# Final layer norm of the last two output tiles, their stores, and the pacing of GpSimd weight splits

A Trainium2 kernel in raw Bass, reviewed for correctness before it was run.

## The reference

~~~python
import math
import jax, jax.numpy as jnp
from jax import lax
import numpy as np
D_MODEL = 1024
BATCH = 1
SEQ = 1024
DEPTH = 2
N_MEM = 256
HEAD_DIM = 64
N_DIL_HEADS = 12
DIL_WIDTH = N_DIL_HEADS * HEAD_DIM
DIL_PATTERNS = ((128, 1), (512, 4), (2048, 16))
BLOCK = 128
N_SGU_GROUPS = 12
SGU_GROUP_DIM = 64
SGU_WIDTH = N_SGU_GROUPS * SGU_GROUP_DIM
CHUNK = 128
N_MEM_HEADS = 4
MEM_WIDTH = N_MEM_HEADS * HEAD_DIM
MIX_WIDTH = DIL_WIDTH + MEM_WIDTH
D_FF = ((-(-8 * D_MODEL // 3) + 255) // 256) * 256
DN_ALPHA = (2 * DEPTH) ** 0.25
DN_BETA = (8 * DEPTH) ** -0.25
N_A = (DEPTH + 1) // 2
N_B = DEPTH // 2
IN_A = 3 * DIL_WIDTH + MEM_WIDTH
IN_B = 2 * SGU_WIDTH + MEM_WIDTH
LN_EPS = 1e-5
kernel_name = "hybrid_dilated_gmlp_memory_deepnorm"
def layer_norm(x, g, b):
    xf = x.astype(jnp.float32)
    mu = xf.mean(-1, keepdims=True)
    var = jnp.square(xf - mu).mean(-1, keepdims=True)
    y = (xf - mu) * lax.rsqrt(var + LN_EPS)
    return (y * g.astype(jnp.float32) + b.astype(jnp.float32)).astype(x.dtype)
def alibi_slopes(n):
    return jnp.exp2(-8.0 * (jnp.arange(n, dtype=jnp.float32) + 1.0) / n)
def band_pattern(q, k, v, slopes, window, dil):
    B, S, H, Dh = q.shape
    steps_max = window // dil
    L = S // dil
    n_blk = -(-L // BLOCK)
    Lp = n_blk * BLOCK
    def sub(t):
        return t.reshape(B, L, dil, H, Dh)
    qs = jnp.pad(sub(q), ((0, 0), (0, Lp - L), (0, 0), (0, 0), (0, 0)))
    qs = qs.reshape(B, n_blk, BLOCK, dil, H, Dh)
    def banded_keys(t):
        tp = jnp.pad(sub(t), ((0, 0), (BLOCK, Lp - L), (0, 0), (0, 0), (0, 0)))
        prev = tp[:, :Lp].reshape(B, n_blk, BLOCK, dil, H, Dh)
        cur = tp[:, BLOCK:].reshape(B, n_blk, BLOCK, dil, H, Dh)
        return jnp.concatenate([prev, cur], axis=2)
    kb = banded_keys(k)
    vb = banded_keys(v)
    s = jnp.einsum('bnqrhd,bnkrhd->bnrhqk', qs, kb).astype(jnp.float32) * (Dh ** -0.5)
    qi = jnp.arange(BLOCK)[:, None]
    ki = jnp.arange(2 * BLOCK)[None, :]
    steps = qi + BLOCK - ki
    key_idx = (jnp.arange(n_blk) * BLOCK)[:, None, None] - BLOCK + ki[None]
    valid = (steps >= 0) & (steps <= steps_max) & (key_idx >= 0)
    bias = -slopes[:, None, None] * (steps * dil).astype(jnp.float32)[None]
    s = s + bias[None, None, None]
    s = jnp.where(valid[None, :, None, None], s, -jnp.inf)
    m = s.max(-1, keepdims=True)
    p = jnp.exp(s - m)
    den = p.sum(-1)
    lse = m[..., 0] + jnp.log(den)
    o = jnp.einsum('bnrhqk,bnkrhd->bnqrhd', p.astype(v.dtype), vb)
    o = o / jnp.moveaxis(den, -1, 2)[..., None].astype(o.dtype)
    o = o.reshape(B, Lp, dil, H, Dh)[:, :L].reshape(B, S, H, Dh)
    lse = jnp.moveaxis(lse, -1, 2).reshape(B, Lp, dil, H)[:, :L].reshape(B, S, H)
    return o, lse
def dilated_attention(q, k, v):
    slopes = alibi_slopes(q.shape[2])
    outs, lses = [], []
    for window, dil in DIL_PATTERNS:
        o, lse = band_pattern(q, k, v, slopes, window, dil)
        outs.append(o)
        lses.append(lse)
    w = jax.nn.softmax(jnp.stack(lses, 0), axis=0).astype(q.dtype)
    return jnp.einsum('pbsh,pbshd->bshd', w, jnp.stack(outs, 0))
def causal_chunk_sgu(u, v, ln_g, ln_b, w_s, b_s):
    B, S, _ = v.shape
    v = layer_norm(v, ln_g, ln_b)
    vc = v.reshape(B, S // CHUNK, CHUNK, N_SGU_GROUPS, SGU_GROUP_DIM)
    ws = w_s * jnp.tril(jnp.ones((CHUNK, CHUNK), w_s.dtype))
    mixed = jnp.einsum('gts,bnsgc->bntgc', ws, vc) + b_s.T[None, None, :, :, None]
    return u * mixed.reshape(B, S, SGU_WIDTH)
def memory_attention(qm, mk, mv):
    s = jnp.einsum('bshd,bmhd->bhsm', qm, mk).astype(jnp.float32) * (HEAD_DIM ** -0.5)
    p = jax.nn.softmax(s, axis=-1).astype(mv.dtype)
    return jnp.einsum('bhsm,bmhd->bshd', p, mv)
def setup_inputs(seed: int = 0) -> dict:
    key = jax.random.key(seed)
    ks = jax.random.split(key, 18)
    f32 = jnp.float32
    D = D_MODEL
    def nrm(k, shape, scale):
        return jax.random.normal(k, shape, f32) * scale
    return {
        "x": nrm(ks[0], (BATCH, SEQ, D), 1.0),
        "mem": nrm(ks[1], (BATCH, N_MEM, D), 1.0),
        "a_w_in": nrm(ks[2], (N_A, D, IN_A), D ** -0.5),
        "b_w_in": nrm(ks[3], (N_B, D, IN_B), D ** -0.5),
        "sgu_ln_g": 1.0 + nrm(ks[4], (N_B, SGU_WIDTH), 0.02),
        "sgu_ln_b": nrm(ks[5], (N_B, SGU_WIDTH), 0.02),
        "sgu_w_s": nrm(ks[6], (N_B, N_SGU_GROUPS, CHUNK, CHUNK), CHUNK ** -0.5),
        "sgu_b_s": 1.0 + nrm(ks[7], (N_B, N_SGU_GROUPS, CHUNK), 0.02),
        "w_mem_kv": nrm(ks[8], (DEPTH, D, 2 * MEM_WIDTH), D ** -0.5),
        "w_out": nrm(ks[9], (DEPTH, MIX_WIDTH, D), DN_BETA * MIX_WIDTH ** -0.5),
        "ln_mix_g": 1.0 + nrm(ks[10], (DEPTH, D), 0.02),
        "ln_mix_b": nrm(ks[11], (DEPTH, D), 0.02),
        "w_gate": nrm(ks[12], (DEPTH, D, D_FF), D ** -0.5),
        "w_up": nrm(ks[13], (DEPTH, D, D_FF), D ** -0.5),
        "w_down": nrm(ks[14], (DEPTH, D_FF, D), DN_BETA * D_FF ** -0.5),
        "ln_ffn_g": 1.0 + nrm(ks[15], (DEPTH, D), 0.02),
        "ln_ffn_b": nrm(ks[16], (DEPTH, D), 0.02),
    }
def reference(x, mem, a_w_in, b_w_in, sgu_ln_g, sgu_ln_b, sgu_w_s, sgu_b_s, w_mem_kv, w_out,
              ln_mix_g, ln_mix_b, w_gate, w_up, w_down, ln_ffn_g, ln_ffn_b):
    B, S, _ = x.shape
    for i in range(DEPTH):
        j = i // 2
        mk, mv = jnp.split(mem @ w_mem_kv[i], 2, axis=-1)
        mk = mk.reshape(B, N_MEM, N_MEM_HEADS, HEAD_DIM)
        mv = mv.reshape(B, N_MEM, N_MEM_HEADS, HEAD_DIM)
        if i % 2 == 0:
            h = x @ a_w_in[j]
            q, k, v, qm = jnp.split(h, [DIL_WIDTH, 2 * DIL_WIDTH, 3 * DIL_WIDTH], axis=-1)
            hs = (B, S, N_DIL_HEADS, HEAD_DIM)
            mix = dilated_attention(q.reshape(hs), k.reshape(hs), v.reshape(hs)).reshape(B, S, DIL_WIDTH)
        else:
            h = x @ b_w_in[j]
            u, v, qm = jnp.split(h, [SGU_WIDTH, 2 * SGU_WIDTH], axis=-1)
            mix = causal_chunk_sgu(jax.nn.gelu(u), jax.nn.gelu(v), sgu_ln_g[j], sgu_ln_b[j],
                                   sgu_w_s[j], sgu_b_s[j])
        mo = memory_attention(qm.reshape(B, S, N_MEM_HEADS, HEAD_DIM), mk, mv).reshape(B, S, MEM_WIDTH)
        y = jnp.concatenate([mix, mo], axis=-1) @ w_out[i]
        x = layer_norm(DN_ALPHA * x + y, ln_mix_g[i], ln_mix_b[i])
        f = (jax.nn.silu(x @ w_gate[i]) * (x @ w_up[i])) @ w_down[i]
        x = layer_norm(DN_ALPHA * x + f, ln_ffn_g[i], ln_ffn_b[i])
    return x
_drawn_inputs = setup_inputs
def setup_inputs(seed=0):
    import zlib
    import numpy as np
    out = dict(_drawn_inputs(seed))
    spreads = {}
    factors = {}
    for name, (base, spread) in spreads.items():
        noise = np.random.default_rng([zlib.crc32(name.encode()), seed]).standard_normal(out[name].shape)
        drawn = base * np.exp(spread * noise) if base else spread * noise
        out[name] = __import__('jax').numpy.asarray(drawn.astype(out[name].dtype))
    for name, factor in factors.items():
        out[name] = (out[name] * factor).astype(out[name].dtype)
    return out
~~~

## The kernel before

This version passed the check below.

Parts that the change does not touch are left out, as marked.

~~~python
import numpy as np
import concourse.bass as bass
import concourse.mybir as mybir
F32 = mybir.dt.float32
F32R = mybir.dt.float32r
ALU = mybir.AluOpType
ACT = mybir.ActivationFunctionType
P = 128
S = 1024
D = 1024
M = 256
HD = 64
NT = S // P
KT = D // P
DIL_W = 768
MEM_W = 256
NDP = DIL_W // P
NMP = MEM_W // P
FF = 2816
NG = DIL_W // HD
NF = FF // P
NS = NF - 4
NCONV = 2
LAST = NS + 1
ALPHA = float((2 * 2) ** 0.25)
EPS = 1e-5
PATTERNS = ((128, 1), (512, 4), (2048, 16))
UNIT = 1024
WS = 6
RS = 2
QSCALE = HD ** -0.5
U_MEM = (0, 44)
U_DIL = 6
U_V, U_U = 50, 57
U_OUT = (24, 63)
U_FFN = (32, 71)
U_END = 83
KB = 1024
A_XTH, A_XTL, A_XR = 0, 32 * KB, 64 * KB
A_WH, A_WL, A_RAW = 96 * KB, 120 * KB, 144 * KB
A_MV, A_MO, A_X = 152 * KB, 176 * KB, 184 * KB
A_SMALL = 206 * KB
# ... lines 43 to 50 left out
def build(nc, a, out):
# ... lines 52 to 55 left out
    def sem(name):
        if name not in sems:
            sems[name] = nc.alloc_semaphore(name)
# ... lines 59 to 61 left out
    XR = at("XR", [P, NT, D], F32, A_XR)
# ... lines 63 to 69 left out
    RB = at("RB", [P, 2, 2, HD], F32, A_WL + 19 * KB + 512)
# ... lines 71 to 75 left out
    MO = at("MO", [P, NMP, S], F32, A_MO)
# ... lines 77 to 100 left out
    B = at("B", [P, 2, S], F32, A_X + 12 * KB)
# ... lines 102 to 109 left out
    V = at("V", [P, DIL_W // M, NT, M], F32, A_MV)
# ... lines 111 to 119 left out
    RING = (A_MO, A_MO + 4 * KB, A_X + 14 * KB, A_X + 18 * KB)
# ... lines 121 to 151 left out
    ps = nc.alloc_psum_tensor("ps", [P, 8 * 512], F32)
# ... lines 153 to 171 left out
    VUNITS = [50, 51, 53, 54, 55, 56]
# ... lines 173 to 229 left out
    PAIRS = [("mem", 0), ("mem", 1)] + [("dil", p) for p in range(NDP)] + [("mem", 2), ("mem", 3)]
    STREAMS = (range(0, 8), range(8, 10))
    SU = 2
    RECIP_AT = 3
# ... lines 234 to 260 left out
    ITEMS = [sum(len(items(kind_of(x))) for x in range(g)) for g in range(len(PAIRS) + 1)]
    UNITS = [sum(n_units(kind_of(x), n) for x in range(g) for n in range(16)) for g in range(len(PAIRS) + 1)]
    KV = [sum(nh(kind_of(x)) for x in range(g)) for g in range(len(PAIRS) + 1)]
# ... lines 264 to 271 left out
    def probs_of(g, n, c0, c1):
        G = 16 * g + n
# ... lines 274 to 307 left out
    VFILLS = [("vp", 0, 0), ("q", 9, 1)] + [("vp", n, 0) for n in range(1, NT)]
    GROUPS = [(what, g, h) for g in range(8) for h in range(2) for what in "qkv"
              if what == "q" or h < nh(kind_of(g))]
    OPENING = {("k", 0, 0): 6, ("v", 0, 0): 3, ("q", 0, 1): 7}
    LATE = [("q", 9, 0)] + VFILLS
    BANK1 = {("q", 8, 0): 0, ("k", 8, 0): 1, ("v", 8, 0): 2, ("q", 8, 1): 2, ("v", 9, 0): 7, ("k", 9, 0): 7,
             **{x: 3 - n % 2 for n, x in enumerate(LATE)}}
    BEFORE = {("q", 8, 1): ("v", 8, 0), ("k", 9, 0): ("v", 9, 0), ("vp", 0, 0): ("q", 8, 1),
# ... lines 316 to 344 left out
    TAIL_FILLS = {0: 5, 1: 6, 2: 7}
    BESIDE = {-12: (0, range(1)), -6: (0, range(1, 2)), -3: (1, range(1)), -1: (1, range(1, 2))}
# ... lines 347 to 379 left out
    LEAD = {"mem": 2, "dil": 1}
# ... lines 381 to 458 left out
    def scores_pe(pe, g, n):
# ... lines 460 to 466 left out
        for h in range(n_units(kind, n)):
# ... lines 468 to 471 left out
            K = bf.K(g, hd, h)[:, 0:nb]
# ... lines 473 to 489 left out
    def pv_pe(pe, g, i):
# ... lines 491 to 494 left out
        C = 4 * g + c
# ... lines 496 to 506 left out
        for k in range(2):
            V = bf.Vs[:, v_slot(g, lo + k), hd, :]
# ... lines 509 to 513 left out
    def recip_pe(pe, g, c):
        C = 4 * g + c
# ... lines 516 to 611 left out
    def rden_act(act, g, c):
        C = 4 * g + c
# ... lines 614 to 618 left out
    def o_copy_act(act, g, c):
        C = 4 * g + c
# ... lines 621 to 644 left out
    def q_dve(dve, g, h):
        bf = buf(g)
        cs = slice(h * 512, h * 512 + 512)
        for hd in range(2):
            dve.wait_ge(*at_("q_high", 2 * rank(g, "q", h) + hd + 1))
            nc.vector.scalar_tensor_tensor(bf.Ql[hd][own(hd), cs], bank(proj_bank(g, "q", h))[own(hd), :], QSCALE,
                                           bf.Qh[own(hd), hd, cs].bitcast(F32), ALU.mult,
                                           ALU.subtract).then_inc(at_("q_low"), 1)
    def k_dve(dve, g, h):
        n = proj_cols(g, "k")
        for hd in range(2):
            K = buf(g).K(g, hd, h)
            dve.wait_ge(*at_("k_high", 2 * rank(g, "k", h) + hd + 1))
            nc.vector.tensor_tensor(K[other(hd), 0:n], bank(proj_bank(g, "k", h), n)[own(hd), :],
                                    K[own(hd), 0:n].bitcast(F32), ALU.subtract).then_inc(at_("k_low"), 1)
    def v_dve(dve, g, h):
        m = proj_cols(g, "v") // P
# ... lines 662 to 692 left out
    def pt_low_dve(dve, g, i):
# ... lines 694 to 697 left out
        nc.vector.tensor_tensor(PTl[:, b:b + n, :], bank(4 + gi % 2, n * P).rearrange("p (k q) -> p k q", q=P),
                                PTh[:, b:b + n, :].bitcast(F32), ALU.subtract).then_inc(at_("pt_low"), 1)
    def rden_dve(dve, g, c):
        C = 4 * g + c
        dve.wait_ge(*at_("probs", 16 * g + 4 * c + 4))
        if C >= 1:
            dve.wait_ge(*at_("rden", C))
        nc.vector.reciprocal(rden[:, 0:4], den[:, 4 * c:4 * c + 4]).then_inc(at_("inverse"), 1)
    def halves_dve(dve, g, c):
        C = 4 * g + c
# ... lines 708 to 714 left out
    def mix_dve(dve, g, c):
        C = 4 * g + c
# ... lines 717 to 720 left out
        dve.wait_ge(*at_("rden_turned", C + 1))
        nc.vector.tensor_tensor(dst, bank(6 + C % 2, 256), Os[:, :], ALU.mult).then_inc(at_("mixed"), 1)
    def out_dve(dve, t):
        if t % 2 == 0:
# ... lines 725 to 757 left out
    def turn_pe(pe, g, t, src, nk=KT, bb=0):
        if t >= 2:
            pe.wait_ge(*g("xt_low", t - 1))
        b = bb + 2 * (t % 2)
        for k in range(nk):
# ... lines 763 to 772 left out
    def turn_dve(dve, g, t, nk=KT, bb=0, high=XTh, low=XTl):
        dve.wait_ge(*g("xt_high", t + 1))
        nc.vector.tensor_tensor(low[:, 0:nk, t * P:(t + 1) * P], turned(t, nk, bb),
                                high[:, 0:nk, t * P:(t + 1) * P].bitcast(F32), ALU.subtract).then_inc(g("xt_low"), 1)
    def acc_bank(g, c, n):
        if isinstance(c, int) and c == 0 and n < 4 and g in go:
            return n if g is go[1] else (2, 3, 0, 1)[n]
        return 4 + n % 4
    def acc_pe(pe, g, c, u, lhs, rhs, ready, after=None, tiles=range(NT), halves=range(2)):
        pe.wait_ge(split_done, u + 2)
        for t in tiles:
# ... lines 784 to 796 left out
    def acc_dve(dve, g, c, t, scaled=None, halves=range(2)):
        for h in halves:
# ... lines 799 to 801 left out
            if scaled:
                nc.vector.scalar_tensor_tensor(x, x, scaled, bank(acc_bank(g, c, n)), ALU.mult,
                                               ALU.add).then_inc(g("added"), 1)
            else:
                nc.vector.tensor_tensor(x, x, bank(4 + n % 4), ALU.add).then_inc(g("added"), 1)
    def row_bank(g, j):
        if j < KT and g is gf[0]:
# ... lines 809 to 812 left out
    def row_turn(pe, g, j, c):
        h, k = j // KT, j % KT
        if k == 0:
            pe.wait_ge(*g("normed", 4 * h + 4))
        if j == KT or (j == 0 and g is gf[0]):
            pe.wait_ge(*g("added", c * 16 + 8 * (h + 1 if g is gf[0] else 2) + g.credit))
# ... lines 819 to 833 left out
    def row_act(act, g, j):
# ... lines 835 to 837 left out
        if j >= 3:
            act.wait_ge(*g("xt_low", j - 2))
        k = j % KT
        nc.scalar.activation(fbuf[:, j % 3, :], bank(row_bank(g, j)[0]), ACT.Identity, bias=gcol[:, 1, k:k + 1],
                             scale=gcol[:, 0, k:k + 1]).then_inc(g("affine"), 1)
        if j % 2:
            nc.scalar.activation(xt_unit(XTh, j), bank(row_bank(g, j)[0]), ACT.Identity, bias=gcol[:, 1, k:k + 1],
                                 scale=gcol[:, 0, k:k + 1]).then_inc(g("odd_high"), 1)
    def row_dve(dve, g, j):
        k = j % KT
        if j % 2 == 0:
            dve.wait_ge(*g("affine", j + 1))
            nc.vector.tensor_scalar(xt_unit(XTh, j), bank(row_bank(g, j)[0]), gcol[:, 0, k:k + 1], gcol[:, 1, k:k + 1],
                                    ALU.mult, ALU.add).then_inc(g("even_high"), 1)
        dve.wait_ge(*row_read(g, j))
        nc.vector.tensor_tensor(xt_unit(XTl, j), fbuf[:, j % 3, :], xt_unit(XTh, j).bitcast(F32),
                                ALU.subtract).then_inc(g("xt_low"), 1)
    DVE_GAIN, DVE_SHIFT = (6, 7), (1, 3, 5, 6, 7)
    def shifted(g, t):
        if g is gf[1] and t in DVE_SHIFT:
            return sem("final_dve"), DVE_SHIFT.index(t) + 1
        n = t if g is not gf[1] else sum(q not in DVE_SHIFT for q in range(t))
        return g("shifted", n + 1)
    def stats_dve(dve, g, c, t, halves=range(2)):
        for h in halves:
            dve.wait_ge(*g("added", c * 16 + 2 * t + h + 1 + g.credit))
            nc.vector.bn_stats(st[:, t, h, :], XR[:, t, h * 512:(h + 1) * 512]).then_inc(g("partial"), 1)
        if 1 not in halves:
            return
        dve.wait_ge(*g("partial", 2 * t + 2))
        nc.vector.bn_aggr(mv[:, t, :], st[:, t, 0:2, :].rearrange("p a b -> p (a b)")).then_inc(g("stats"), 1)
    def rstd_dve(dve, g, t):
        dve.wait_ge(*g("root", t + 1))
        nc.vector.reciprocal(rstd[:, t:t + 1], rstd[:, t:t + 1]).then_inc(g("inverse"), 1)
        dve.wait_ge(*g("inverse", t + 1))
        nc.vector.tensor_scalar(nmr[:, t:t + 1], mv[:, t, 0:1], rstd[:, t:t + 1], -1.0, ALU.mult,
                                ALU.mult).then_inc(g("rstd"), 1)
    def norm_dve(dve, g, c, tiles):
        for t in tiles:
            acc_dve(dve, g, c, t, halves=range(1))
            stats_dve(dve, g, c, t, halves=range(1))
            acc_dve(dve, g, c, t, halves=range(1, 2))
            if t > tiles[0]:
                rstd_dve(dve, g, t - 1)
            stats_dve(dve, g, c, t, halves=range(1, 2))
        rstd_dve(dve, g, tiles[-1])
    def out_norm_dve(dve, g, c):
        norm_dve(dve, g, c, range(5))
        acc_dve(dve, g, c, 5)
        for j in range(2):
            row_dve(dve, g, j)
        acc_dve(dve, g, c, 6)
        for j in range(2, 4):
            row_dve(dve, g, j)
        stats_dve(dve, g, c, 5)
        acc_dve(dve, g, c, 7)
        rstd_dve(dve, g, 5)
        for j in range(4, KT):
            row_dve(dve, g, j)
        stats_dve(dve, g, c, 6)
        stats_dve(dve, g, c, 7)
        rstd_dve(dve, g, 6)
        rstd_dve(dve, g, 7)
    def final_dve(dve, q):
        g = gf[1]
        if q in DVE_GAIN:
            dve.wait_ge(*g("normed", q + 1))
            nc.vector.tensor_tensor(XR[:, q, :], XR[:, q, :], gb[:, 0, :], ALU.mult).then_inc(sem("final_gain"), 1)
            dve.wait_ge(sem("final_gain"), DVE_GAIN.index(q) + 1)
        elif q in DVE_SHIFT:
            dve.wait_ge(*g("gained", q + 1))
        if q in DVE_SHIFT:
            nc.vector.tensor_tensor(XR[:, q, :], XR[:, q, :], gb[:, 1, :], ALU.add).then_inc(sem("final_dve"), 1)
    def root_act(act, g, t):
        act.wait_ge(*g("stats", t + 1))
        nc.scalar.activation(rstd[:, t:t + 1], mv[:, t, 1:2], ACT.Sqrt, bias=eps[:, 0:1]).then_inc(g("root"), 1)
    def normalise_act(act, g, t):
        act.wait_ge(*g("rstd", t + 1))
        nc.scalar.activation(XR[:, t, :], XR[:, t, :], ACT.Identity, bias=nmr[:, t:t + 1],
                             scale=rstd[:, t:t + 1]).then_inc(g("normed"), 1)
    def norm_act(act, g, tiles):
        for t in tiles:
            if t > tiles[0]:
                normalise_act(act, g, t - 1)
            root_act(act, g, t)
        normalise_act(act, g, tiles[-1])
    def out_norm_act(act, g):
        norm_act(act, g, range(5))
# ... lines 926 to 928 left out
        for j in range(4, 6):
            row_act(act, g, j)
        normalise_act(act, g, 5)
        for j in range(6, KT):
            row_act(act, g, j)
        root_act(act, g, 6)
        root_act(act, g, 7)
        normalise_act(act, g, 6)
        normalise_act(act, g, 7)
    def norm_pool(pool, g, tiles, done=0, last=False):
        pool.wait_ge(*g("gb_landed", 32))
        gain, shift = (g_mem[:, 0, :], b_mem[:, 0, :]) if g is gf[0] else (gb[:, 0, :], gb[:, 1, :])
        for n, t in enumerate(tiles, done):
            if last:
                pool.wait_ge(*g("normed", t + 1))
                if t in DVE_GAIN:
                    continue
            else:
                pool.wait_ge(*g("row_turned", KT * (t // 4 + 1)))
            nc.gpsimd.tensor_tensor(XR[:, t, :], XR[:, t, :], gain, ALU.mult).then_inc(g("gained"), 1)
            if last and t in DVE_SHIFT:
                continue
            pool.wait_ge(*g("gained", n + 1))
            nc.gpsimd.tensor_tensor(XR[:, t, :], XR[:, t, :], shift, ALU.add).then_inc(g("shifted"), 1)
    def gains_pool(pool, g):
        pool.wait_ge(*g("gb_landed", 32))
        for t in range(NT):
            nc.gpsimd.tensor_tensor(XR[:, t, :], XR[:, t, :], gb[:, 0, :], ALU.mult).then_inc(g("gained"), 1)
    def shifts_pool(pool, L):
        pool.wait_ge(*go[L]("gb_scaled", 1))
        for t in range(NT):
            pool.wait_ge(*gf[L]("added", 2 * t + 2 + gf[L].credit))
            nc.gpsimd.tensor_tensor(XR[:, t, :], XR[:, t, :], gb[:, 1, :], ALU.add).then_inc(go[L]("shifted"), 1)
    def load_cols(eng, g, gain, shift):
        with nc.allow_non_contiguous_dma(reason="1024 gains and shifts, once"):
# ... lines 964 to 977 left out
    NORM = {"row_turned": 2 * KT, "affine": 2 * KT, "odd_high": KT, "even_high": KT, "xt_low": 2 * KT, "stats": NT, "root": NT, "partial": 2 * NT, "inverse": NT,
            "rstd": NT, "normed": NT, "gained": NT, "shifted": NT, "gb_landed": 32,
            "col_landed": 32, "gb_scaled": 1}
    OUT = {**NORM, "product": 16 * KT // 2, "added": 16 * KT // 2}
    MUL = {"prod": 7 * NS, "low": 7 * NS, "high": 7 * NS, "sum": 4 * NS, "tmp": 3 * NS, "comb": 3 * NS,
# ... lines 983 to 985 left out
    FFN = {**NORM, "product": 16 * (LAST + 1), "added": 16 * (LAST + 1),
# ... lines 987 to 992 left out
    def ffn_slots(L):
        return [slot_of(U_FFN[L] + j) for j in range(6)]
    def ffn_pe(pe, L, c, first, last):
        g = gf[L]
        sl = ffn_slots(L)
# ... lines 998 to 1000 left out
        def ready(t):
            if t % 4 == 0:
                pe.wait_ge(*g("hid_low", c * 4 + 2 * (t // 4) + 2 + 2))
        def products(tiles, after=None):
            acc_pe(pe, g, LAST if last else 0, u + 4,
                   lambda k, t: (hidh[:, k, t * P:(t + 1) * P], hidl[:, k, t * P:(t + 1) * P]), down, ready, after, tiles)
        def halves(units):
            for k in range(2):
                pe.wait_ge(*g("hid_low", c * 4 + 3 + k + 2))
                for n in units:
                    t, h = n // 2, n % 2
                    if k == 0:
                        pe.wait_ge(*g("added", LAST * 16 + n - 3 + g.credit))
                    mm = three(bank(4 + n % 4), hidh[:, k, t * P:(t + 1) * P], hidl[:, k, t * P:(t + 1) * P],
                               down[k][0][:, h * 512:(h + 1) * 512], down[k][1][:, h * 512:(h + 1) * 512],
# ... lines 1016 to 1018 left out
        if first:
            pe.wait_ge(split_done, u + 2)
            for k in range(KT):
                if k in (3, 4):
                    row_turn(pe, go[L], 3 + k, None)
                pe.wait_ge(*go[L]("xt_low", k + 1))
                for j, name in enumerate(("gate", "up")):
                    mm = three(bank(j), *wtile(sl[j], k), XTh[:, k, 0:512], XTl[:, k, 0:512], k == 0, k == KT - 1)
# ... lines 1027 to 1029 left out
        for i in range(start, 4):
# ... lines 1031 to 1036 left out
            if first and i == 2:
                for k in range(KT):
                    pe.wait_ge(*go[L]("xt_low", KT + k + 1))
                    for j, name in enumerate(("gate", "up")):
                        mm = three(bank(j), *wtile(sl[j], k), XTh[:, k, 512:1024], XTl[:, k, 512:1024], k == 0, k == KT - 1)
# ... lines 1042 to 1057 left out
        if last and L == 0:
            pe.wait_ge(*g("gated", c * 4 + 2 + 1 + 2))
            pe.wait_ge(*g("xt_low", KT))
            proj_pe(pe, "q", 8, 0, 0, KT)
            products(range(4, NT), after_last)
# ... lines 1063 to 1069 left out
    def turn_memory_pe(pe, t):
# ... lines 1071 to 1073 left out
        else:
            pe.wait_ge(*gf[0]("added", 16 * (LAST + 1) - 2 + gf[0].credit))
        turn_pe(pe, gm[1], t, columns(memraw[:, 1 - t, :]), bb=1 + t)
    def ffn_silu(act, L, c, i):
# ... lines 1078 to 1086 left out
    def ffn_gated(dve, L, c, i):
# ... lines 1088 to 1091 left out
        nc.vector.tensor_tensor(hid[:, i % 2, :], silu[:, i % 2, :], bank(2 * (i % 2) + 1),
                                ALU.mult).then_inc(g("gated"), 1)
    def ffn_low(dve, L, c, i):
        g = gf[L]
        h, m = i // 2, i % 2
        dve.wait_ge(*g("hid_high", c * 4 + i + 1))
        nc.vector.tensor_tensor(hidl[:, m, h * 512:(h + 1) * 512], hid[:, i % 2, :],
                                hidh[:, m, h * 512:(h + 1) * 512].bitcast(F32),
                                ALU.subtract).then_inc(g("hid_low"), 1)
    T_JOBS = [(3, 2, 0), (3, 3, 1), (3, 0, 2), (3, 1, 3), (2, 2, 0), (2, 3, 1), (2, 0, 2), (2, 1, 3),
              (4, 2, 0), (4, 3, 1), (1, 2, 0), (1, 3, 1), (1, 0, 0), (1, 1, 1), (4, 0, 2), (4, 1, 3)]
    W_HIGH = {1: 1, 2: 2, 4: 3, 3: 4, 5: 5, 6: 6, 7: 7}
    W_LOW = {1: 1, 2: 2, 4: 3, 3: 4, 5: 5, 6: 6, 7: 7}
# ... lines 1105 to 1137 left out
    def t_dve(dve, L, j):
# ... lines 1139 to 1141 left out
        if n == 4:
            nc.vector.scalar_tensor_tensor(low, bank(b), -1.0, high.bitcast(F32), ALU.mult,
                                           ALU.subtract).then_inc(gs[L]("t_low"), 1)
        else:
            nc.vector.tensor_tensor(low, bank(b), high.bitcast(F32), ALU.subtract).then_inc(gs[L]("t_low"), 1)
    R_BANK = (1, 0, 2, 3)
    def r_pe(pe, L, k):
# ... lines 1149 to 1158 left out
    def r_dve(dve, L, k):
        high, low = right(1)(k)
        dve.wait_ge(*gs[L]("r_high", k + 1))
        nc.vector.tensor_tensor(low, bank(R_BANK[k]), high.bitcast(F32), ALU.subtract).then_inc(gs[L]("r_low"), 1)
    def mul_prod(pe, L, b, w, n, start=False):
        r = (w - 1) % 4
        for k in range(KT // 2):
# ... lines 1166 to 1170 left out
    def mul_down_pe(pe, L, s, units):
        for n in units:
# ... lines 1173 to 1180 left out
            mm.then_inc(gf[L]("product"), 1)
    def mul_pe(pe, L, s, first=False):
        g = gs[L]
        def down(a, b):
# ... lines 1185 to 1441 left out
    MIX_AT = {4: (0, 1, 2, 3), 5: (4, 5), 6: (6, 7), 7: (8, 9), 8: (10, 11)}
# ... lines 1443 to 1481 left out
    def sgu_act(act):
        act.wait_ge(*at_("raw_copied", NT))
        nc.scalar.activation(V[:, 0, :, :], V[:, 0, :, :], ACT.Gelu_apprx_tanh).then_inc(gvp("gelu"), 1)
        for n in range(NT, 3 * NT):
# ... lines 1486 to 1498 left out
            if n >= 2 * NT and n % 4 == 3:
                t0 = n % NT - 3
                act.wait_ge(*gsg("stats", t0 + 4))
                nc.scalar.activation(rstd[:, t0:t0 + 4], mv[:, t0:t0 + 4, 1], ACT.Sqrt,
                                     bias=eps[:, 0:1]).then_inc(gsg("root"), 1)
        def gelu(n):
            act.wait_ge(*gup("product", n + 1))
# ... lines 1506 to 1508 left out
        act.wait_ge(*gsg("nmr", 1))
        act.wait_ge(*gsg("normed", 4))
        for q in range(4, NT):
            nc.scalar.activation(value_rows(q), value_rows(q), ACT.Identity, bias=nmr[:, q:q + 1],
                                 scale=rstd[:, q:q + 1]).then_inc(gsg("normed"), 1)
        gelu(0)
        gelu(1)
# ... lines 1516 to 1540 left out
    def sgu_dve(dve):
        for n in range(3 * NT):
# ... lines 1543 to 1545 left out
            if n == 16:
                dve.wait_ge(*gsg("ws_high", 1))
                nc.vector.tensor_tensor(WSl[:, :, :], ps[:, 2048:2048 + NG * P].rearrange("p (g t) -> p g t", t=P),
                                        WSh[:, :, :].bitcast(F32), ALU.subtract).then_inc(gsg("ws_low"), 1)
            if j == 2:
                dve.wait_ge(*gsg("partial", n + 1))
                nc.vector.bn_aggr(mv[:, t, :], st[:, t, :, :].rearrange("p a b -> p (a b)")).then_inc(gsg("stats"), 1)
                if t % 4 == 3:
                    t0 = t - 3
                    dve.wait_ge(*gsg("root", t // 4 + 1))
                    nc.vector.reciprocal(rstd[:, t0:t0 + 4], rstd[:, t0:t0 + 4]).then_inc(gsg("rstd"), 1)
                    dve.wait_ge(*gsg("rstd", t // 4 + 1))
                    dve.wait_ge(*gsg("gb_landed", 32))
                    if t0:
                        nc.vector.scalar_tensor_tensor(nmr[:, t0:t0 + 4], mv[:, t0:t0 + 4, 0], -1.0, rstd[:, t0:t0 + 4],
                                                       ALU.mult, ALU.mult).then_inc(gsg("nmr"), 1)
                    for q in range(t0, t0 + 4):
                        if t0 == 0:
                            nc.vector.tensor_scalar(value_rows(q), value_rows(q), mv[:, q, 0:1], rstd[:, q:q + 1],
                                                    ALU.subtract, ALU.mult).then_inc(gsg("normed"), 1)
                        dve.wait_ge(*gsg("normed", q + 1))
                        nc.vector.tensor_tensor(value_rows(q), value_rows(q), over(0), ALU.mult).then_inc(gsg("gained"), 1)
                        if t0:
                            dve.wait_ge(*gsg("gained", q + 1))
                            nc.vector.tensor_tensor(value_rows(q), value_rows(q), over(1),
                                                    ALU.add).then_inc(gsg("shifted_late"), 1)
        dve.wait_ge(*gsg("bs_landed", 16))
        def gate(i):
            dve.wait_ge(*gsg("spatial", i + 1))
            nc.vector.tensor_scalar(head(i), bank(4 + i % 4).rearrange("p (t c) -> p t c", c=HD),
                                    bst[:, i:i + 1], None, ALU.add).then_inc(gsg("gate"), 1)
        def gated(n):
            dve.wait_ge(*gup("gelu", n + 1))
            dve.wait_ge(*gsg("gate", 4 * (n // NT) + 4))
            nc.vector.tensor_tensor(channels(n), channels(n), ub[:, n % 2, :], ALU.mult).then_inc(gup("gated"), 1)
        for n in sorted(MIX_AT):
            for i in MIX_AT[n]:
                dve.wait_ge(*gsg("v_high", i + 1))
                nc.vector.tensor_tensor(VSl[:, i % 2, :, :], head(i),
                                        VSh[:, i % 2, :, :].bitcast(F32), ALU.subtract).then_inc(gsg("v_low"), 1)
                if n == 4 and i:
                    gate(i - 1)
# ... lines 1588 to 1595 left out
        def turn(t):
# ... lines 1597 to 1599 left out
            nc.vector.tensor_tensor(XTl[:, 6:8, ts], MO[:, :, ts], XTh[:, 6:8, ts].bitcast(F32),
                                    ALU.subtract).then_inc(gup("mo_low"), 1)
        for n in range(5, 3 * NT):
            gated(n)
# ... lines 1604 to 1611 left out
    def sgu_pool(pool):
        for t in range(NT // 2):
            pool.wait_ge(*gsg("gained", t + 1))
            nc.gpsimd.tensor_tensor(value_rows(t), value_rows(t), over(1), ALU.add).then_inc(gsg("shifted"), 1)
    X_FROM = [0, 1, 2, 4, 6, 8]
    def x_banks(t):
        return 4 if t >= 6 else 2 * (t % 2)
    X_PARTS = len(X_FROM) - 1
    MIX_ORDER = [0, 1, 2, 3, 4, 6, 7, 5]
# ... lines 1621 to 1623 left out
    def _(sp):
# ... lines 1625 to 1631 left out
        def second_units():
# ... lines 1633 to 1639 left out
            load(sp, VUNITS[0], cols(w[1], wv))
            sp.wait_ge(*gf[0]("xt_low", 2 * KT))
            load_row(sp, gf[0], a["ln_ffn_g"][0], g_mem[:, 0, :])
            load(sp, VUNITS[1], cols(w[1], wv + P))
# ... lines 1644 to 1697 left out
            sp.wait_ge(*g("low", 7 * NS))
            chunk(1, NF - 2)
        mem_units()
        for p in range(NDP):
            for j in range(3):
                load(sp, U_DIL + 3 * p + j, cols(w[0], j * DIL_W + p * P))
                if j == 1 and p:
                    load_bias(p - 1)
        out_units(0)
        ffn_units(0)
        second_units()
        for j in range(6):
            load(sp, U_U + j, cols(w[1], j * P))
        out_units(1)
        ffn_units(1)
        for t in range(NT):
            sp.wait_ge(*shifted(gf[1], t))
            sp.dma_start(out[0, t * P:(t + 1) * P, :], XR[:, t, :]).then_inc(sem("stored"), 16)
        sp.wait_ge(sem("stored"), 16 * NT)
    @block.gpsimd
    def _(pool):
        nc.gpsimd.memset(zcol[:, :], 0.0).then_inc(sem("zcol_set"), 1)
        pool.wait_ge(sem("zcol_set"), 1)
        def mix_pool(pool, i):
            if i == 0:
                pool.wait_ge(*at_("v_proj", KV[8]))
                pool.wait_ge(*at_("mixed", 28))
            j = MIX_ORDER[i]
            if j == KT - 1:
                pool.wait_ge(sem("last_low"), 1)
            src = mixT[:, j, :] if j < NDP else MO[:, j - NDP, :]
            nc.gpsimd.tensor_tensor(XTh[:, j, :], src, zcol[:, 0:1].to_broadcast([P, S]), ALU.add
                                    ).then_inc(sem("mix_high"), 1)
            pool.wait_ge(sem("mix_high"), i + 1)
            nc.gpsimd.tensor_tensor(XTl[:, j, :], src, XTh[:, j, :].bitcast(F32), ALU.subtract
                                    ).then_inc(sem("mix_low"), 1)
        attention_over = at_("mixed", 32)
        for u in range(U_FFN[0]):
            if u == U_OUT[0] + 3:
                for i in range(KT - 1):
                    mix_pool(pool, i)
            split(pool, u, attention_over if U_OUT[0] + 3 <= u < U_OUT[0] + 6 else None)
        def ffn_units(L):
            for j in range(6):
                split(pool, U_FFN[L] + j, dst=(Wdh[j - 4][:, :], Wdl[j - 4][:, :]) if j >= 4 else None)
            pool.wait_ge(*go[L]("xt_low", 2 * KT))
            gains_pool(pool, go[L])
            mul_sums_pool(pool, L, 0)
            low_pool(pool, L, 0, 4)
            low_pool(pool, L, 0, 3)
            shifts_pool(pool, L)
            mul_pool(pool, L, 0, first=True)
            with pool.Fori(1, NS - 1) as s:
                mul_pool(pool, L, s)
            mul_pool(pool, L, NS - 1, last=True)
            down_pool(pool, L, NS - 1)
            for j in range(6):
                split(pool, U_FFN[L] + 6 + j, gs[L]("prod", 7 * (NS - 1) + (3, 3, 5, 5, 6, 6)[j]))
        ffn_units(0)
        for u in range(44, 48):
            split(pool, u)
        nc.gpsimd.memset(Buf1.Ql[0][:, :].bitcast(F32), 0.0).then_inc(at_("cleared_again"), 1)
        pool.wait_ge(*gm[1]("xt_turned", 1))
        nc.gpsimd.memset(Buf1.Ql[1][:, :].bitcast(F32), 0.0).then_inc(at_("cleared_again"), 1)
        for u in (48, 49):
            split(pool, u)
        pool.wait_ge(*gf[0]("xt_low", 2 * KT))
        for u in range(VUNITS[0], 53):
            split(pool, u)
        norm_pool(pool, gf[0], range(4))
        split(pool, VUNITS[2])
        norm_pool(pool, gf[0], range(4, NT), 4)
        split(pool, VUNITS[3], at_("pv", ITEMS[10]))
        for j in range(4, 6):
            split(pool, VUNITS[j], at_("mixed", 40))
        sgu_start(pool)
        for u in range(U_U, U_U + 4):
            split(pool, u)
        sgu_pool(pool)
        pool.wait_ge(*gsg("v_low", NG))
        for u in range(U_U + 4, U_FFN[1]):
            split(pool, u)
        ffn_units(1)
        norm_pool(pool, gf[1], range(NT), last=True)
    @block.tensor
    def _(pe):
        pe.wait_ge(sem("const_landed"), 16)
        def turn_x(t):
            if t in X_FROM:
                pe.wait_ge(sem(f"x_landed{X_FROM.index(t)}"), 16)
            turn_pe(pe, gi, t, columns(XR[:, t, :]), bb=x_banks(t))
        def ready_first(g, i):
            if (g, i) == (0, 0):
                pe.wait_ge(*gi("xt_low", NT))
        for t in range(2):
            pe.wait_ge(sem(f"mem_tile{t}"), 16)
            turn_pe(pe, gm[0], t, columns(memraw[:, t, :]), bb=4)
        turn_x(0)
        pe.wait_ge(*gm[0]("xt_low", 1))
        turn_x(1)
        pe.wait_ge(*gm[0]("xt_low", 2))
        proj_pe(pe, "k", 0, 0, 0, KT)
        for t in range(2, 6):
            turn_x(t)
        proj_pe(pe, "q", 0, 0, 0, KT)
        pe.wait_ge(*gi("xt_low", 6))
        turn_x(6)
        pe.wait_ge(*at_("k_low", 2))
        turn_x(7)
        proj_pe(pe, "v", 0, 0, 0, 3)
        for L in range(2):
            if L == 0:
                attention_pe(pe, 0, ready_first)
            else:
# ... lines 1812 to 1817 left out
                proj_pe(pe, "q", 9, 0, 6, KT)
                pe.wait_ge(*gm[1]("xt_low", 2))
                for j in (KT + 2, KT + 3):
                    row_turn(pe, gf[0], j, LAST)
# ... lines 1822 to 1844 left out
    def _(act):
# ... lines 1846 to 1863 left out
        for L in range(2):
# ... lines 1865 to 1872 left out
            out_norm_act(act, go[L])
            act.wait_ge(*go[L]("gb_landed", 32))
            nc.scalar.activation(gb[:, 1, :], gb[:, 1, :], ACT.Copy, scale=ALPHA).then_inc(go[L]("gb_scaled"), 1)
            ffn_first(lambda j: row_act(act, go[L], j), lambda i: ffn_silu(act, L, 0, i), lambda i: ffn_high(act, L, 0, i))
            act.wait_ge(*go[L]("xt_low", 2 * KT))
            nc.scalar.activation(plus[:, :], ident[:, :], ACT.Copy).then_inc(gs[L]("signs"), 1)
            nc.scalar.activation(minus[:, :], ident[:, :], ACT.Copy, scale=-1.0).then_inc(gs[L]("signs"), 1)
# ... lines 1880 to 1889 left out
            mul_last_act(act, L)
            act.wait_ge(*gf[L]("product", 16 * LAST))
            if L == 0:
                act.wait_ge(sem("mix_low"), KT - 1)
# ... lines 1894 to 1911 left out
            if L == 0:
                act.wait_ge(*gf[0]("hid_low", 4 * NCONV + 2))
                load_row(act, gf[0], a["ln_ffn_b"][0], b_mem[:, 0, :])
                q_act(act, 8, 0)
                norm_act(act, gf[0], range(4, NT - 1))
                act.wait_ge(*gf[0]("product", 16 * (LAST + 1)))
                turn_act(act, gm[1], 0, bb=1, high=memTh)
                root_act(act, gf[0], NT - 1)
                normalise_act(act, gf[0], NT - 1)
                turn_act(act, gm[1], 1, bb=2, high=memTh)
                for j in range(KT, 2 * KT):
                    row_act(act, gf[0], j)
                    if j == KT + 3:
                        k_act(act, 8, 0)
                    if j == KT + 5:
                        v_act(act, 8, 0)
                v_high_act(act, 8, 0)
            else:
                norm_act(act, gf[1], range(4, NT))
    @block.vector
    def _(dve):
        def clear_queries():
            nc.vector.memset(Buf0.Ql[0][HD:P, :].bitcast(F32), 0.0).then_inc(at_("cleared"), 1)
            nc.vector.memset(Buf0.Ql[1][0:HD, :].bitcast(F32), 0.0).then_inc(at_("cleared"), 1)
        nc.vector.memset(eps[:, :], EPS).then_inc(sem("eps_set"), 1)
        for pt in (PTh, PTl):
            nc.vector.memset(pt[:, 0, :].bitcast(F32), 0.0).then_inc(at_("cleared"), 1)
        for t in range(2):
            turn_dve(dve, gm[0], t, bb=4, high=memTh, low=memTl)
        for t in range(2):
            turn_dve(dve, gi, t, bb=x_banks(t))
        k_dve(dve, 0, 0)
        for t in range(2, 6):
            turn_dve(dve, gi, t, bb=x_banks(t))
# ... lines 1946 to 1951 left out
        for L in range(2):
            attention_dve(dve, L)
            if L == 0:
                out_dve(dve, 1)
                dve.wait_ge(sem("last_high"), 1)
                nc.vector.tensor_tensor(XTl[:, NDP - 1, :], mixL[:, :], XTh[:, NDP - 1, :].bitcast(F32),
                                        ALU.subtract).then_inc(sem("last_low"), 1)
            else:
                sgu_dve(dve)
# ... lines 1961 to 1973 left out
            for t in range(NT):
                dve.wait_ge(*go[L]("gained", t + 1))
                acc_dve(dve, gf[L], 0, t, ALPHA)
                for j in (2 * t, 2 * t + 1):
                    t_dve(dve, L, j)
            mul_dve(dve, L, 0, first=True)
            dve.wait_ge(*go[L]("shifted", NT))
            with dve.Fori(1, NS - 1) as s:
                mul_dve(dve, L, s)
# ... lines 1983 to 1987 left out
                    if L == 0:
                        for j in range(4):
                            row_dve(dve, gf[0], j)
                        ffn_gated(dve, 0, 1, 2)
                        ffn_low(dve, 0, 1, 2)
                        for j in range(4, KT):
                            row_dve(dve, gf[0], j)
                        continue
                    else:
                        for q in range(3):
                            final_dve(dve, q)
                ffn_gated(dve, L, 1, i)
                ffn_low(dve, L, 1, i)
            if L == 1:
                final_dve(dve, 3)
                norm_dve(dve, gf[1], LAST, range(4, NT))
                for q in range(4, NT):
                    final_dve(dve, q)
            else:
                norm_dve(dve, gf[0], LAST, range(4, NT))
                for t in range(2):
                    turn_dve(dve, gm[1], t, bb=1 + t, high=memTh, low=memTl)
                for j in range(KT, 2 * KT):
                    row_dve(dve, gf[0], j)
                    if j == KT + 5:
                        dve.wait_ge(*at_("cleared_again", 2))
                        q_dve(dve, 8, 0)
                    if j == KT + 3:
                        k_dve(dve, 8, 0)
                v_dve(dve, 8, 0)
    block.__exit__(None, None, None)
_INS = ["x", "mem", "a_w_in", "b_w_in", "sgu_ln_g", "sgu_ln_b", "sgu_w_s", "sgu_b_s", "w_mem_kv", "w_out",
        "ln_mix_g", "ln_mix_b", "w_gate", "w_up", "w_down", "ln_ffn_g", "ln_ffn_b"]
def kernel(**inputs):
# ... lines 2022 to 2026 left out
    a = {n: nc.dram_tensor(f"in_{n}", v.shape, mybir.dt.from_np(v.dtype), kind="ExternalInput").ap()
         for n, v in arrays.items()}
    out = nc.dram_tensor("out_0", (1, S, D), F32, kind="ExternalOutput").ap()
# ... lines 2030 to 2033 left out
~~~

## The change

The change shortens the kernel's tail. The last tile (7) skips ScalarE's normalise step: VectorE computes (x − mean)·gain while ScalarE takes the square root, then applies 1/std and the shift in one more instruction. Tile 6 takes its gain and shift on VectorE, with the shift and the store cut into two halves so that the first half leaves early, while GpSimd works on tiles 0 to 5. Two new waits also hold GpSimd's weight splits back until the first eight transposed rows are done, so that they do not run beside VectorE's row work.

~~~diff
--- before.py
+++ after.py
@@ -851,9 +851,9 @@
                                     ALU.mult, ALU.add).then_inc(g("even_high"), 1)
         dve.wait_ge(*row_read(g, j))
         nc.vector.tensor_tensor(xt_unit(XTl, j), fbuf[:, j % 3, :], xt_unit(XTh, j).bitcast(F32),
                                 ALU.subtract).then_inc(g("xt_low"), 1)
-    DVE_GAIN, DVE_SHIFT = (6, 7), (1, 3, 5, 6, 7)
+    DVE_SHIFT = (1, 3, 7)
     def shifted(g, t):
         if g is gf[1] and t in DVE_SHIFT:
             return sem("final_dve"), DVE_SHIFT.index(t) + 1
         n = t if g is not gf[1] else sum(q not in DVE_SHIFT for q in range(t))
@@ -871,17 +871,18 @@
         nc.vector.reciprocal(rstd[:, t:t + 1], rstd[:, t:t + 1]).then_inc(g("inverse"), 1)
         dve.wait_ge(*g("inverse", t + 1))
         nc.vector.tensor_scalar(nmr[:, t:t + 1], mv[:, t, 0:1], rstd[:, t:t + 1], -1.0, ALU.mult,
                                 ALU.mult).then_inc(g("rstd"), 1)
-    def norm_dve(dve, g, c, tiles):
+    def norm_dve(dve, g, c, tiles, closed=True):
         for t in tiles:
             acc_dve(dve, g, c, t, halves=range(1))
             stats_dve(dve, g, c, t, halves=range(1))
             acc_dve(dve, g, c, t, halves=range(1, 2))
             if t > tiles[0]:
                 rstd_dve(dve, g, t - 1)
             stats_dve(dve, g, c, t, halves=range(1, 2))
-        rstd_dve(dve, g, tiles[-1])
+        if closed:
+            rstd_dve(dve, g, tiles[-1])
     def out_norm_dve(dve, g, c):
         norm_dve(dve, g, c, range(5))
         acc_dve(dve, g, c, 5)
         for j in range(2):
@@ -898,17 +899,28 @@
         stats_dve(dve, g, c, 7)
         rstd_dve(dve, g, 6)
         rstd_dve(dve, g, 7)
     def final_dve(dve, q):
+        if q in DVE_SHIFT:
+            dve.wait_ge(*gf[1]("gained", q + 1))
+            nc.vector.tensor_tensor(XR[:, q, :], XR[:, q, :], gb[:, 1, :], ALU.add).then_inc(sem("final_dve"), 1)
+    def final_last(dve):
         g = gf[1]
-        if q in DVE_GAIN:
-            dve.wait_ge(*g("normed", q + 1))
-            nc.vector.tensor_tensor(XR[:, q, :], XR[:, q, :], gb[:, 0, :], ALU.mult).then_inc(sem("final_gain"), 1)
-            dve.wait_ge(sem("final_gain"), DVE_GAIN.index(q) + 1)
-        elif q in DVE_SHIFT:
-            dve.wait_ge(*g("gained", q + 1))
-        if q in DVE_SHIFT:
-            nc.vector.tensor_tensor(XR[:, q, :], XR[:, q, :], gb[:, 1, :], ALU.add).then_inc(sem("final_dve"), 1)
+        dve.wait_ge(*g("stats", NT))
+        nc.vector.scalar_tensor_tensor(XR[:, 7, :], XR[:, 7, :], mv[:, 7, 0:1], gb[:, 0, :], ALU.subtract,
+                                       ALU.mult).then_inc(sem("final_gain"), 1)
+        dve.wait_ge(*g("root", NT))
+        nc.vector.reciprocal(rstd[:, 7:8], rstd[:, 7:8]).then_inc(g("inverse"), 1)
+        dve.wait_ge(*g("inverse", NT))
+        dve.wait_ge(sem("final_gain"), 1)
+        nc.vector.scalar_tensor_tensor(XR[:, 7, :], XR[:, 7, :], rstd[:, 7:8], gb[:, 1, :], ALU.mult,
+                                       ALU.add).then_inc(sem("final_dve"), 1)
+        dve.wait_ge(*g("normed", 7))
+        nc.vector.tensor_tensor(XR[:, 6, :], XR[:, 6, :], gb[:, 0, :], ALU.mult).then_inc(sem("final_gain"), 1)
+        dve.wait_ge(sem("final_gain"), 2)
+        for h in range(2):
+            hs = slice(h * 512, h * 512 + 512)
+            nc.vector.tensor_tensor(XR[:, 6, hs], XR[:, 6, hs], gb[:, 1, hs], ALU.add).then_inc(sem("final_dve"), 1)
     def root_act(act, g, t):
         act.wait_ge(*g("stats", t + 1))
         nc.scalar.activation(rstd[:, t:t + 1], mv[:, t, 1:2], ACT.Sqrt, bias=eps[:, 0:1]).then_inc(g("root"), 1)
     def normalise_act(act, g, t):
@@ -940,10 +952,8 @@
         gain, shift = (g_mem[:, 0, :], b_mem[:, 0, :]) if g is gf[0] else (gb[:, 0, :], gb[:, 1, :])
         for n, t in enumerate(tiles, done):
             if last:
                 pool.wait_ge(*g("normed", t + 1))
-                if t in DVE_GAIN:
-                    continue
             else:
                 pool.wait_ge(*g("row_turned", KT * (t // 4 + 1)))
             nc.gpsimd.tensor_tensor(XR[:, t, :], XR[:, t, :], gain, ALU.mult).then_inc(g("gained"), 1)
             if last and t in DVE_SHIFT:
@@ -1709,12 +1719,16 @@
         for j in range(6):
             load(sp, U_U + j, cols(w[1], j * P))
         out_units(1)
         ffn_units(1)
-        for t in range(NT):
+        for t in (0, 1, 2, 3, 4, 5, 7):
             sp.wait_ge(*shifted(gf[1], t))
             sp.dma_start(out[0, t * P:(t + 1) * P, :], XR[:, t, :]).then_inc(sem("stored"), 16)
-        sp.wait_ge(sem("stored"), 16 * NT)
+        for h in range(2):
+            hs = slice(h * 512, h * 512 + 512)
+            sp.wait_ge(sem("final_dve"), len(DVE_SHIFT) + h + 1)
+            sp.dma_start(out[0, 6 * P:7 * P, hs], XR[:, 6, hs]).then_inc(sem("stored"), 16)
+        sp.wait_ge(sem("stored"), 16 * (NT + 1))
     @block.gpsimd
     def _(pool):
         nc.gpsimd.memset(zcol[:, :], 0.0).then_inc(sem("zcol_set"), 1)
         pool.wait_ge(sem("zcol_set"), 1)
@@ -1738,8 +1752,10 @@
                     mix_pool(pool, i)
             split(pool, u, attention_over if U_OUT[0] + 3 <= u < U_OUT[0] + 6 else None)
         def ffn_units(L):
             for j in range(6):
+                if j == 4:
+                    pool.wait_ge(*go[L]("xt_low", KT))
                 split(pool, U_FFN[L] + j, dst=(Wdh[j - 4][:, :], Wdl[j - 4][:, :]) if j >= 4 else None)
             pool.wait_ge(*go[L]("xt_low", 2 * KT))
             gains_pool(pool, go[L])
             mul_sums_pool(pool, L, 0)
@@ -1753,8 +1769,9 @@
             down_pool(pool, L, NS - 1)
             for j in range(6):
                 split(pool, U_FFN[L] + 6 + j, gs[L]("prod", 7 * (NS - 1) + (3, 3, 5, 5, 6, 6)[j]))
         ffn_units(0)
+        pool.wait_ge(*gf[0]("xt_low", KT))
         for u in range(44, 48):
             split(pool, u)
         nc.gpsimd.memset(Buf1.Ql[0][:, :].bitcast(F32), 0.0).then_inc(at_("cleared_again"), 1)
         pool.wait_ge(*gm[1]("xt_turned", 1))
@@ -1777,9 +1794,9 @@
         pool.wait_ge(*gsg("v_low", NG))
         for u in range(U_U + 4, U_FFN[1]):
             split(pool, u)
         ffn_units(1)
-        norm_pool(pool, gf[1], range(NT), last=True)
+        norm_pool(pool, gf[1], range(6), last=True)
     @block.tensor
     def _(pe):
         pe.wait_ge(sem("const_landed"), 16)
         def turn_x(t):
@@ -1926,9 +1943,10 @@
                     if j == KT + 5:
                         v_act(act, 8, 0)
                 v_high_act(act, 8, 0)
             else:
-                norm_act(act, gf[1], range(4, NT))
+                norm_act(act, gf[1], range(4, NT - 1))
+                root_act(act, gf[1], NT - 1)
     @block.vector
     def _(dve):
         def clear_queries():
             nc.vector.memset(Buf0.Ql[0][HD:P, :].bitcast(F32), 0.0).then_inc(at_("cleared"), 1)
@@ -1999,11 +2017,10 @@
                 ffn_gated(dve, L, 1, i)
                 ffn_low(dve, L, 1, i)
             if L == 1:
                 final_dve(dve, 3)
-                norm_dve(dve, gf[1], LAST, range(4, NT))
-                for q in range(4, NT):
-                    final_dve(dve, q)
+                norm_dve(dve, gf[1], LAST, range(4, NT), closed=False)
+                final_last(dve)
             else:
                 norm_dve(dve, gf[0], LAST, range(4, NT))
                 for t in range(2):
                     turn_dve(dve, gm[1], t, bb=1 + t, high=memTh, low=memTl)
~~~

## The check

The check is the build for the chip, then a run in the instruction-level simulator with its race detector on. The run must end, and the outputs must be finite and agree with the reference within bounds. The ways it can end:

A. it passes
B. a data race: two accesses to the same memory (SBUF, PSUM or DRAM) that nothing orders, a PSUM bank conflict among them
C. a semaphore race: a wait that different increments can meet, or an increment or clear that is not ordered with a wait and can change what the wait sees
D. deadlock or hang: instructions wait on each other for ever, whether the build finds the cycle, the simulator stops, or the run times out
E. NaN or inf turns up in an output or on the way
F. wrong values: finite, but they differ from the reference by more than the check allows
G. a read of memory that was never written or still holds another tile's data, or an access out of bounds
H. the build refuses the kernel: no space, an operand or instruction that the hardware rules do not allow, or a check of the builder such as low-precision accumulation
I. the chip stops the program with an error

## The review, before the run

**Semaphore counts at the tail.**
- `DVE_SHIFT = (1, 3, 7)`, so `final_dve` reaches 1 (tile 1), 2 (tile 3), 3 (tile 7), then 4 and 5 (halves of tile 6), all from VectorE in program order.
- SP waits 1, 2 and 3 for tiles 1, 3 and 7, then `len(DVE_SHIFT) + h + 1`, which is 4 and 5. These match.
- GpSimd's `shifted` comes from tiles 0, 2, 4 and 5. `shifted()` asks for 1, 2, 3 and 4. These match.
- `gained` counts 1 to 6 over `range(6)`, and `n` equals `t`. `final_dve` needs 2 and 4.
- `stored` has 7 + 2 DMAs, and the wait is 16·9. This is right.
- `final_gain` is 1 for tile 7 and 2 for tile 6, each waited for before its dependent instruction.

**Tail deadlock.**
- VectorE's loop for t=7 runs `rstd_dve(6)`, which needs root 7. ScalarE issues that after `normalise_act(5)`, which needs rstd 6 from VectorE's t=6 trip.
- ScalarE then runs `normalise_act(6)` on rstd 7 and `root_act(…, NT - 1)` on stats 8. VectorE has produced both before `final_last` waits for root 8.
- `normed` ends at 7. The visible waits on it ask for at most 7 in `gf[1]`, because GpSimd now stops at tile 5. No cycle is found.

**Data order, tile 7.**
- `stats_dve` waits for `added` and `partial`, so both halves of XR are written and read before the in-place subtract. `g("stats", NT)` covers `mv`.
- ScalarE writes `rstd[:, 7:8]`, VectorE inverts it after root 8, and `inverse` 8 and `final_gain` 1 precede its use. ScalarE no longer touches XR tile 7.

**Data order, tile 6.**
- `g("normed", 7)` orders ScalarE's write before the multiply. The first half is stored while the second is written, and these are disjoint columns 0–511 and 512–1023.

**`gb` on VectorE.** There is no direct `gb_landed` wait in `final_last`. However, `final_dve(1)` earlier waited for `gained` 2, which GpSimd produces only after `gb_landed` 32. The order is transitive and covers both rows.

**Numerics and operands.** `scalar_tensor_tensor` computes (x − mean)·gain, then ·rstd + shift, which is the same layer norm up to rounding. The pointer scalars are [P,1] columns and all operands start at partition 0.

**New GpSimd wait in `ffn_units`, `go[L]("xt_low", KT)` before j = 4.**
- Rows 0–7 need TensorE's `row_turn`; rows 6 and 7 are issued inside `ffn_pe` after `split_done, u + 2`. Units j = 0 to 3 are split before the wait, so this is satisfied.
- With `RS = 2`, the loads of units 4 and 5 need only units 2 and 3 split, so SP can still reach past unit 5's load.
- Products that need units 4 and 5 come after these rows.

**New GpSimd wait, `gf[0]("xt_low", KT)` before unit 44.**
- Rows 0–7 need tiles 0–3 added and normed, which use down weights already split by the end of `ffn_units(0)`.
- In the visible code TensorE itself waits for `g("xt_low", KT)` before `proj_pe(pe, "q", 8, …)`, the first visible use of layer 1's memory units.
- The remaining route to a cycle is the load of `gcol` for `gf[0]`. If SP issued it behind unit 46's load, it would wait for unit 44's split. That code is not shown. A load placed before unit 46's, or on ScalarE's queue, is harmless.

Both waits only add order, so they cannot open a data race. GpSimd already waited for 2·KT on the same two semaphores, so any later clear is still ordered.

**Other.** `norm_dve` keeps `closed=True` for `gf[0]` and `go`. The visible uses of `DVE_GAIN` are all removed.

**Least trust:** the GpSimd hold before unit 44, because part of SP's order around it is hidden.

Chances: A 86%, B 3%, C 2%, D 5%, E 0.5%, F 1.5%, G 0.5%, H 1%, I 0.5%.
Forecast: A.

## The result

The version passed the check. It also gave the right result on a Trainium2 chip.

## Which parts matter

Each of these was run through the same check:

- the change without its part at lines 1713 to 1742 (from `for t in range(NT):`) of the kernel before: deadlocked ("DeadlockException: Deadlock detected! / simulate(): machine quiescent with 5 timeline(s) still parked — deadlock: /   core 0 I-16067: parked on SemWait { wait: SyncWait { sync_type: semaphore, id: 97, ant_name: Some("barrier_Pool_Activation_PE_DVE_SP_release"), wait_mode: sem_ge_imm, wait_value: Some(1), wait_reg: None }, receive_overhead_ns: 4 }")
- the change without its part at lines 1757 to 1781 (from `for u in range(44, 48):`) of the kernel before: failed with a data race ("RaceCondition: Single-core race (core 0) / READ(XR_51) without proper synchronization with prior op WRITE(XR_51) which is Pool instruction #685, but this READ is only synchronized with Pool instructions through #680. / Prior Instruction I-1265 :  PL TensorTensor wait:S[ffn_normed]>=15 out=[dt.float32@XR_51_set+6144:[[8192, 128], [1, 1024]]] in=[dt.float32@XR_51_set+6144:[[8192, 128], [1, 1024]], dt.float32@gb_93_set:[[2048, 128], [1, 1024]]] op=AluOpType.mult  update:S[ffn_gained]++1")

## Why

The guard on tile 6 carries the change. VectorE already took this tile's gain and shift in the kernel before, through `DVE_GAIN` and `DVE_SHIFT`; the change rewrites how that is kept, in three linked places: who multiplies tile 6, which semaphore the store waits on, and how far each semaphore counts. Both runs with a part left out break this link. Each part also contains one of the two new GpSimd waits, so neither run tests a single edit.

**GpSimd must keep off tile 6.** `final_last` multiplies `XR[:, 6, :]` after `dve.wait_ge(*g("normed", 7))`. That wait orders ScalarE's normalise before the multiply but does not order GpSimd's final loop. What protects the tile is that GpSimd's final loop does not reach it: `norm_pool(pool, gf[1], range(6), last=True)`. The skip `if t in DVE_GAIN: continue` is gone, so this range is now the only guard.

The run without lines 1757 to 1781 restores `range(NT)` and races. The printed offset 6144 is 6·1024, which is tile 6, and `S[ffn_normed]>=15` is 8 from layer 0 plus 7.

The unnamed reader fits VectorE. Its last visible wait on GpSimd is `gained` 4, the multiply of tile 3. From there GpSimd issues tile 4's multiply and add, tile 5's multiply and add, then tile 6's multiply: five instructions on, the distance from #680 to #685. SP's store would have been synchronised through tile 5's add, four instructions on.

**The store must wait on VectorE.** In code order, SP's stores come at the end of SP's program and GpSimd's `norm_pool` at the end of GpSimd's. With `range(6)` and `DVE_SHIFT = (1, 3, 7)`, GpSimd shifts tiles 0, 2, 4 and 5, so `shifted` gains 4.

In the run without lines 1713 to 1742, the old loop reaches t = 6, which is not in `DVE_SHIFT`, and `shifted()` asks for 4 + 1 = 5. SP waits for a fifth increment that GpSimd never issues, which would leave the other engines waiting for SP at the end. The tool prints one of five parked timelines, at the `barrier_Pool_Activation_PE_DVE_SP_release` semaphore. SP's own wait is not printed, so it is deduced from the count.

**Order inside `final_dve`.** The semaphore reads 1, 2 and 3 for tiles 1, 3 and 7, then 4 and 5 for the halves of tile 6. SP waits for 3 before storing tile 7 and for `len(DVE_SHIFT) + h + 1` for the halves. Putting tile 6 first in `final_last` would let its first half satisfy tile 7's wait (not run). Nine stores match `16 * (NT + 1)`.

**Tile 7.** `g("stats", NT)` precedes (x − mean)·gain. `root` 8 precedes the reciprocal, and `inverse` 8 and `final_gain` 1 precede the last instruction. `closed=False` stops `norm_dve` from inverting `rstd[:, 7:8]` a first time. Without it the value would be inverted twice and `inverse` would pass 8 (not run). ScalarE stops normalising at tile 6, so tile 7 is not normalised twice.

**The new GpSimd waits.** The pass shows that neither closes a cycle. No run removes either alone, so whether any result depends on them is not settled. The race above is explained by the restored range and the deadlock by the store count.

## On a chip

This version also gave the right result on a Trainium2 chip, as the result states. The simulator pass leaves open whether the tail became shorter, for which no timing is shown. The Trainium skill's page "SBUF — State Buffer" says that a VectorE instruction with two SBUF inputs contends with a GpSimd instruction that reads SBUF, so the gain from pacing the splits has to be measured.

## The review in hindsight

The forecast was right. What decided it was counting the tail semaphores against their waits: `shifted` up to 4, `final_dve` up to 5 and `stored` at nine DMAs. The run without the new stores failed on this bookkeeping.

There is one real weakness. For tile 6 the review wrote "`g("normed", 7)` orders ScalarE's write before the multiply" and then went on to the store halves. It did not say there that GpSimd is kept off the tile only by `range(6)`, now that the `DVE_GAIN` skip is gone. It mentioned the range for the `gained` count and, in the deadlock check, for the largest wait on `normed`.

It gave the least trust to the hold before unit 44. The runs put the weight on the guard and the stores of tile 6; the hold itself was never removed alone.

## What to carry to other kernels

When work on a tile moves from one engine to another, or the guard that keeps an engine off a tile is rewritten, check three things together: that the other engine's loop does not reach the tile, that the working engine's chain covers every earlier writer and reader, and that the consumer waits on the working engine's semaphore. Recount each semaphore's final value against its largest wait. Here a store asking for a fifth increment where four were issued ended in a deadlock, and a GpSimd loop that covered a tile VectorE works on ended in a race.
